# A change to a kernel

A Trainium2 kernel in raw Bass. Each change is traced through the code before it is run; then its result is given, and at the end why.

## The inputs

From the reference program:

~~~python
D_MODEL = 1024
BATCH = 1
SEQ = 512
DEPTH = 2
DEC_BATCH = 1
DEC_SEQ = 32
PAST_LEN = 512
CHUNK = 64
BAND_CHUNKS = 8
WINDOW_A = BAND_CHUNKS * CHUNK
HA = 8
DHA = 64
HB = 4
DHB = 64
HC = 4
DHC = 128
N_MEM = 256
REL_CLIP = 128
D_FF = 2816
QBLOCK = 128
D_MIX = HA * DHA + HB * 2 * DHB
D_IN = 3 * HA * DHA + 3 * HB * 2 * DHB
EPS = 1e-6
NEG_INF = -1e30
kernel_name = 'streaming_hybrid_band_diff_encoder'
_drawn_inputs = setup_inputs
def setup_inputs(seed: int = 0) -> dict:
    key = jax.random.key(seed)
    ks = jax.random.split(key, 21)
    def nrm(k, shape, scale):
        return jax.random.normal(k, shape, jnp.float32) * scale
    wa = min(WINDOW_A, PAST_LEN)
    return {
        'x_prompt': nrm(ks[0], (BATCH, SEQ, D_MODEL), 1.0),
        'x_sample': nrm(ks[1], (DEC_BATCH, DEC_SEQ, D_MODEL), 1.0),
        'mem_prompt': nrm(ks[2], (BATCH, N_MEM, D_MODEL), 1.0),
        'cache_a_k': nrm(ks[3], (DEPTH, DEC_BATCH, wa, HA, DHA), 1.0),
        'cache_a_v': nrm(ks[4], (DEPTH, DEC_BATCH, wa, HA, DHA), 1.0),
        'cache_b_k': nrm(ks[5], (DEPTH, DEC_BATCH, PAST_LEN, HB, 2, DHB), 1.0),
        'cache_b_v': nrm(ks[6], (DEPTH, DEC_BATCH, PAST_LEN, HB, 2 * DHB), 1.0),
        'cache_mem_k': nrm(ks[7], (DEPTH, DEC_BATCH, N_MEM, HC, DHC), 1.0),
        'cache_mem_v': nrm(ks[8], (DEPTH, DEC_BATCH, N_MEM, HC, DHC), 1.0),
        'norm_g': 1.0 + nrm(ks[9], (DEPTH, 8, D_MODEL), 0.05),
        'w_ffn_gu': nrm(ks[10], (DEPTH, 2, D_MODEL, 2 * D_FF), D_MODEL ** -0.5),
        'w_ffn_dn': nrm(ks[11], (DEPTH, 2, D_FF, D_MODEL), D_FF ** -0.5),
        'w_in': nrm(ks[12], (DEPTH, D_MODEL, D_IN), D_MODEL ** -0.5),
        'rel_bias': nrm(ks[13], (DEPTH, HA, 2 * REL_CLIP + 1), 0.1),
        'diff_lambda': nrm(ks[14], (DEPTH, 4, DHB), 0.1),
        'subln_g': 1.0 + nrm(ks[15], (DEPTH, 2 * DHB), 0.05),
        'w_out': nrm(ks[16], (DEPTH, D_MIX, D_MODEL), D_MIX ** -0.5),
        'mem_norm_g': 1.0 + nrm(ks[17], (DEPTH, D_MODEL), 0.05),
        'w_cq': nrm(ks[18], (DEPTH, D_MODEL, HC * DHC), D_MODEL ** -0.5),
        'w_ckv': nrm(ks[19], (DEPTH, D_MODEL, 2 * HC * DHC), D_MODEL ** -0.5),
        'w_co': nrm(ks[20], (DEPTH, HC * DHC, D_MODEL), (HC * DHC) ** -0.5),
    }
def setup_inputs(seed=0):
    import zlib
    import numpy as np
    out = dict(_drawn_inputs(seed))
    spreads = {}
    factors = {'rel_bias': 5.054}
    for name, (base, spread) in spreads.items():
        noise = np.random.default_rng([zlib.crc32(name.encode()), seed]).standard_normal(out[name].shape)
        drawn = base * np.exp(spread * noise) if base else spread * noise
        out[name] = __import__('jax').numpy.asarray(drawn.astype(out[name].dtype))
    for name, factor in factors.items():
        out[name] = (out[name] * factor).astype(out[name].dtype)
    return out
~~~

## The kernel

This version passes the check below. Parts that the changes do not touch are left out, as marked.

~~~python
import math
import numpy as np
import concourse.bass as bass
import concourse.mybir as mybir
F32 = mybir.dt.float32
F32R = mybir.dt.float32r
ACT = mybir.ActivationFunctionType
ALU = mybir.AluOpType
AX = mybir.AxisListType
DEPTH, D, DFF = 2, 1024, 2816
SEQ, SAMPLE, NMEM, PAST = 512, 32, 256, 512
T = SEQ + SAMPLE
H = T // 2
KD = D // 128
KF = DFF // 128
NT = SEQ // 128
# ... lines 17 to 46 left out
def rows_of(i):
    return 128 if i < NT else SAMPLE
def keys_of(unit):
# ... lines 50 to 69 stand in the diff
            for kind, tile in caches.get(t, []):
                uses.append(use("cache", of_kind=kind, tile=tile, cache=n["cache"]))
                n["cache"] += 1
            if t < len(units):
                u = units[t]
                u["unit"] = n["unit"]
# ... lines 76 to 85 stand in the diff
                    if u["kind"] != "C":
                        s["biased"] = n["biased"]
                        n["biased"] += 1
# ... lines 89 to 95 stand in the diff
                    u["combined"] = n["combined"]
                    n["combined"] += 1
                u["turn_copies"] = 2 if u["i"] == NT and u["kind"] != "C" else 1
                u["turned"] = n["turned"] + u["turn_copies"]
                n["turned"] += u["turn_copies"]
# ... lines 101 to 124 stand in the diff
    (y_prompt, y_sample, p_a_k, p_a_v, p_b_k, p_b_v, p_mem_k, p_mem_v,
     s_a_k, s_a_v, s_b_k, s_b_v) = outs
    at = [(16512 + 31) // 32 * 32]
    def place(name, shape, dtype=F32, offset=None):
        size = int(np.prod(shape[1:])) * 4
        if offset is None:
            offset = at[0]
            at[0] += (size + 31) // 32 * 32
        return nc.alloc_sbuf_tensor_at(name, shape, dtype, offset=offset)
    x = place("x", [128, KD, T])
# ... lines 135 to 140 stand in the diff
    w_lo = place("w_lo", [128, 2, DNB * 128], F32R)
    square = place("square", [128, 2, T])
    sumsq = place("sumsq", [128, T])
# ... lines 144 to 157 left out
    sub_gain = place("sub_gain", [128, 1])
# ... lines 159 to 167 stand in the diff
    meminv = place("meminv", [128, 2])
# ... lines 169 to 172 left out
    arena = at[0]
# ... lines 174 to 185 left out
    kc_t = place("kc_t", [128, 4, PAST])
# ... lines 187 to 192 left out
    probs = place("probs", [128, 4, T])
    probs_t = place("probs_t", [128, 2, 512])
    k_nat = place("k_nat", [128, NT + 1, 512], offset=k_nat_at)
    o_nat = place("o_nat", [128, 4, NT + 1, 128])
    y_mix = place("y_mix", [128, KD, T], offset=arena)
    qc = place("qc", [128, 4, T], offset=arena + KD * T * 4)
# ... lines 199 to 203 left out
    cmk_t = place("cmk_t", [128, 4, NMEM], offset=kc_t_at)
# ... lines 205 to 209 left out
    headsquare = place("headsquare", [128, 128], offset=fresh_at)
# ... lines 211 to 215 left out
    gains_nat = place("gains_nat", [18, D], offset=arena + 24576)
    sub_nat = place("sub_nat", [DEPTH, 128], offset=arena + 28672)
    lam_in = place("lam_in", [128, DEPTH, 4, 64], offset=arena + 29696)
# ... lines 219 to 226 stand in the diff
    flat = psum[:, :, :].rearrange("p b n -> p (b n)")
    rev_dram = nc.dram_tensor("bias_rev_dram", [16, 768], F32, kind="Internal").ap()
    tab_dram = nc.dram_tensor("bias_tab_dram", [16, 128, TABW], F32, kind="Internal").ap()
    def sem(name):
        return nc.alloc_semaphore(name)
# ... lines 232 to 253 left out
    tab_loaded = [sem(f"tab_loaded{s}") for s in range(2)]
# ... lines 255 to 261 stand in the diff
    mem_loaded, mem_sq, mem_root, mem_inv, mem_normed = [sem("mem_" + n) for n in ("loaded", "sq", "root", "inv", "normed")]
# ... lines 263 to 267 left out
    cross_tile, setup_vals, gains_now, rowinverted = sem("cross_tile"), sem("setup_vals"), sem("gains_now"), sem("rowinverted")
# ... lines 269 to 273 left out
    def tile_of(tensor, k):
        if isinstance(k, int):
            return tensor[:, k, :]
# ... lines 277 to 282 stand in the diff
    w_dn_v = w_ffn_dn.rearrange("l f (k p) n -> (l f) p k n", p=128)
# ... lines 284 to 286 left out
    w_cq_v = w_cq.rearrange("l (k p) n -> l p k n", p=128)
# ... lines 288 to 295 stand in the diff
            return split_lo, l * TOTAL["split"] + it["split"] + 1
        if it["of"]["kind"] == "C":
            return expd, l * TOTAL["expd"] + it["expd"] + 1
        return biased, l * TOTAL["biased"] + it["biased"] + 1
    def in_bank(g, m):
# ... lines 301 to 307 stand in the diff
    fl2 = lambda t: t.rearrange("l b t h m d -> l (b t) (h m d)")
# ... lines 309 to 311 left out
    def _(sp):
        def load(pair, slot, src, first=False, n=8):
            if not first:
                sp.wait_ge(w_hi_ready, 2 * pair + slot - 1)
                sp.wait_ge(w_lo_ready, 2 * pair + slot - 1)
                settled(sp)
            blocks = w_blocks(w_raw, slot, n).rearrange("p (k n) -> p k n", k=src.shape[1])
            sp.dma_start(blocks, src).then_inc(w_loaded[slot], 16)
# ... lines 320 to 338 left out
        v_cache = [fl(cache_a_v), fl(cache_b_v)]
# ... lines 340 to 353 stand in the diff
            base = l * PAIRS
# ... lines 355 to 357 left out
            sp.wait_ge(chunk_done, (l * PAIRS + AT_IN) * 2)
            load_cache_keys(l, 0, 0)
            load_cache_keys(l, 0, 1)
            sp.dma_start(vc[:, :, :], v_cache[0][l].rearrange("(k p) n -> p k n", p=128)).then_inc(vc_loaded, 16)
            sp.wait_ge(tab_masked, 16)
# ... lines 363 to 367 left out
            load_cache_keys(l, 0, 2)
            load_cache_keys(l, 0, 3)
            load_cache_keys(l, 1, 0)
            load_cache_keys(l, 1, 1)
            for h in range(2, 8):
                load_table(l, h)
            load_cache_keys(l, 1, 2)
            load_cache_keys(l, 1, 3)
            sp.wait_ge(values_done, l * TOTAL["unit"] + 8 * (NT + 1))
            sp.dma_start(vc[:, :, :], v_cache[1][l].rearrange("(k p) n -> p k n", p=128)).then_inc(vc_loaded, 16)
            sp.wait_ge(values_done, l * TOTAL["unit"] + 12 * (NT + 1))
            sp.wait_ge(v_stored, l * 64 + 64)
            sp.dma_start(mem[:, :, :], mem_prompt.rearrange("b (k p) d -> p (b k) d", p=128)).then_inc(mem_loaded, 16)
            sp.dma_start(cmk_nat[:, :, :], fl(cache_mem_k)[l].rearrange("(k p) n -> p k n", p=128)).then_inc(cmk_loaded, 16)
            sp.dma_start(cmv[:, :, :], fl(cache_mem_v)[l].rearrange("(k p) n -> p k n", p=128)).then_inc(cmv_loaded, 16)
# ... lines 383 to 394 left out
    def _(pool):
# ... lines 396 to 422 left out
        def store_keys(l, g, prompt, sample):
# ... lines 424 to 427 left out
            pool.dma_start(sample[l], k_nat[0:SAMPLE, NT, :]).then_inc(k_stored, 16)
        def store_values(l, g, prompt, sample):
# ... lines 430 to 434 left out
            pool.dma_start(sample[l], v_nat[0:SAMPLE, NT, g * 512:(g + 1) * 512]).then_inc(v_stored, 16)
        def pad_query(l, it):
            u, (side, place_) = it["of"], it["pad"]
            part = slice(64 * side, 64 * side + 64)
# ... lines 439 to 445 stand in the diff
        k_outs = [(fl(p_a_k), fl(s_a_k)), (fl2(p_b_k), fl2(s_b_k))]
        v_outs = [(fl(p_a_v), fl(s_a_v)), (fl(p_b_v), fl(s_b_v))]
        for l in range(DEPTH):
            store_keys(l, 0, *k_outs[0])
            store_values(l, 0, *v_outs[0])
# ... lines 451 to 457 stand in the diff
                        store_values(l, 1, *v_outs[1])
# ... lines 459 to 469 left out
    def _(pe):
        def turn(out, src):
            rows = src.shape[0]
            return pe.transpose(out, src, ident[0:rows, 0:rows])
        def chunk(pair, slot, bank, inputs, blocks, first, last, count=None):
# ... lines 475 to 481 left out
        def product(slot, b, bank, xs, start, stop, half=None):
# ... lines 483 to 491 left out
        def half_chunk(pair, slot, bank, inputs, blocks, half, first, last, before=None):
# ... lines 493 to 498 left out
        def token_sums(sums, half, bank, col):
            for i, start in enumerate(GROUPS):
                t = half * H + start
                mm = pe.matmul(psum[:, bank, col + i:col + i + 1], sums[:, t:t + 128], ones[:, 0:1], start=True, stop=True)
# ... lines 503 to 607 left out
            chunk(pair, 1, 2 * parity, h_in, range(DNB, KF), False, True).then_inc(chunk_done, 1)
# ... lines 609 to 617 stand in the diff
                            pe.wait_ge(cmk_loaded, l * 16 + 16)
                            src = cmk_nat[:, tile, :]
                        else:
# ... lines 621 to 639 stand in the diff
                    if u["kind"] == "B":
                        pe.wait_ge(combined, l * TOTAL["combined"] + u["combined"] + 1)
                    else:
                        pe.wait_ge(expd, l * TOTAL["expd"] + u["scores"][0]["expd"] + 1)
                    if u["unit"] == 0:
                        pe.wait_ge(nat_kept, l * 32 + 32)
                    if u["unit"] >= 2:
                        pe.wait_ge(turned_kept, l * TOTAL["turned"] + UNITS[u["unit"] - 2]["turned"])
# ... lines 648 to 650 left out
                    for k in range((n + 127) // 128):
                        keys = min(128, n - k * 128)
                        mm = turn(psum[0:keys, 4 + ub, k * rows:(k + 1) * rows], p[0:rows, k * 128:k * 128 + keys])
                    mm.then_inc(turned, 1)
                for u in step["value"]:
# ... lines 656 to 660 left out
                    if u["i"] == NT:
                        if u["kind"] == "C":
                            pe.wait_ge(cmv_loaded, l * 16 + 16)
                        else:
                            pe.wait_ge(vc_loaded, l * 32 + (16 if u["kind"] == "A" else 32))
                    tiles = (n + 127) // 128
                    tile = h // 2 if u["kind"] == "A" else h
                    for k in range(tiles):
                        keys = min(128, n - k * 128)
                        at_ = tile * 128 + (512 if u["kind"] == "B" else 0)
# ... lines 671 to 674 left out
                        else:
                            v = v_nat[0:keys, k, at_:at_ + 128]
                        mm = pe.matmul(psum[0:rows, 6 + ub, 0:128],
# ... lines 678 to 684 stand in the diff
            if u["kind"] == "C":
# ... lines 686 to 701 stand in the diff
        for k in range(KD):
            turn(psum[:, 4, k * 18:(k + 1) * 18], gains_nat[:, k * 128:(k + 1) * 128])
        turn(psum[:, 4, KD * 18:KD * 18 + 2], sub_nat[:, :]).then_inc(setup_t, 1)
        pe.wait_ge(x_loaded, 32)
        for k in range(KD):
            if k >= 2:
                pe.wait_ge(x_ready, k - 1)
            for i in range(NT + 1):
                mm = turn(slot_ap(k % 2, 128, rows_of(i), i * 128),
                          x_nat[0:rows_of(i), i, k * 128:(k + 1) * 128])
            mm.then_inc(x_turned, 1)
        pe.wait_ge(x_ready, KD)
        pe.wait_ge(setup_vals, 5)
        for l in range(DEPTH):
            base = l * PAIRS
            ffn(l, 0)
            def turn_fresh(g, m):
                index = g * 8 + m - 4
                pe.wait_ge(fresh_ready, l * 24 + g * 12 + m + 1)
                par = m % 2
                if not (isinstance(g, int) and g == 0 and m < 6):
                    pe.wait_ge(nat_kept, l * 32 + 2 * index - 2)
                for i in range(NT + 1):
                    mm = turn(flat[0:rows_of(i), 2048 + par * 1024 + i * 128:2048 + par * 1024 + i * 128 + 128],
# ... lines 726 to 752 left out
            for m in range(KD):
                if m >= 2:
                    pe.wait_ge(y_ready, y_count(l, 1, m - 2))
                if m in (5, 6):
                    pe.wait_ge(mem_normed, l * 2 + 2)
                    for k in range(4 * (m - 5), 4 * (m - 4)):
                        if k >= 4:
                            pe.wait_ge(m_lo_ready, l * 8 + k - 3)
                        for i in range(2):
                            mm = turn(psum[:, 4 + k % 4, i * 128:(i + 1) * 128], mem[:, i, k * 128:(k + 1) * 128])
# ... lines 763 to 771 left out
            for m in range(KD + 1):
# ... lines 773 to 780 left out
                if m >= 1:
# ... lines 782 to 785 left out
                    src = mk_t[:, t, :] if t < 4 else mv_t[:, t % 2, :]
                    for i in range(2):
                        mm = turn(psum[:, 2 + t % 2, i * 128:(i + 1) * 128], src[:, i * 128:(i + 1) * 128])
# ... lines 789 to 836 left out
    def _(act):
        def copy(out, src, scale=1.0):
            return act.activation(out, src, ACT.Copy, scale=scale)
        def cut_hi(pair, slot, first=False, n=8):
# ... lines 841 to 844 left out
        def keep_y(y, l, st, p, post, bank):
# ... lines 846 to 850 left out
            if half is None:
                src, sq, dst = banks(bank), two(square[:, m % 2, :]), two(y[:, m, :])
            else:
                src, sq, dst = psum[:, bank + half, 0:H], square[:, m % 2, cols], y[:, m, cols]
# ... lines 855 to 895 left out
        def ffn(l, f, post, gain):
# ... lines 897 to 928 left out
            more = l + 1 < DEPTH or f == 0
# ... lines 930 to 938 left out
                root_of_y(l, st, 1)
# ... lines 940 to 945 stand in the diff
                    rows, n, s = rows_of(u["i"]), keys_of(u), it["score"]
                    p = probs_at(it)[0:rows, 0:n]
                    if u["kind"] == "C":
# ... lines 949 to 960 stand in the diff
                            scale_table(l, 0)
                for u in step["turn"]:
                    ub, rows, n = u["unit"] % 2, rows_of(u["i"]), keys_of(u)
                    act.wait_ge(turned, l * TOTAL["unit"] + u["unit"] + 1)
                    if u["unit"] >= 2:
                        act.wait_ge(values_done, l * TOTAL["unit"] + u["unit"] - 1)
                    full = n // 128 * rows
                    copy(probs_t[:, ub, 0:full], psum[:, 4 + ub, 0:full]).then_inc(turned_kept, 1)
# ... lines 969 to 974 stand in the diff
        act.dma_start(x_nat[:, 0:NT, :], x_prompt.rearrange("b (i p) d -> p (b i) d", p=128)).then_inc(x_loaded, 16)
        act.dma_start(x_nat[0:SAMPLE, NT, :], x_sample[0]).then_inc(x_loaded, 16)
# ... lines 977 to 981 left out
        act.activation(lam_exp[:, :], lam_dot[:, :], ACT.Exp).then_inc(lam_exps, 1)
# ... lines 983 to 991 left out
        for l in range(DEPTH):
# ... lines 993 to 995 left out
            for g in range(2):
                for m in range(12):
# ... lines 998 to 1003 left out
                    if m < 8:
                        act.wait_ge(fresh_ready, l * 24 + g * 12 + m + 1)
                        copy(qk[:, g * 8 + m, :], fresh[:, m % 2, :], scale=0.125 if m < 4 else 1.0).then_inc(qk_kept, 1)
            warm(ACT.Exp)
# ... lines 1008 to 1013 stand in the diff
                    for i in range(2):
                        if i == 1:
                            act.wait_ge(mem_sq, l * 2 + 1)
                        act.activation(memsquare[:, :], mem[:, i, :], ACT.Square, accum_out=memsq[:, i:i + 1]).then_inc(mem_sq, 1)
                    act.wait_ge(mem_sq, l * 2 + 2)
                    act.activation(memroot[:, :], memsq[:, :], ACT.Sqrt, bias=eps[:, :], scale=1.0 / D).then_inc(mem_root, 1)
                if m in (5, 6):
                    for k in range(4 * (m - 5), 4 * (m - 4)):
                        act.wait_ge(mem_turned, l * 8 + k + 1)
                        act.activation(m_hi[:, k, :], psum[:, 4 + k % 4, 0:NMEM], ACT.Copy, scale=gains[:, k, 9:10]).then_inc(m_hi_ready, 1)
# ... lines 1024 to 1078 left out
    def _(dve):
        def stt(out, a, scalar, b, op0, op1):
            return dve.scalar_tensor_tensor(out=out, in0=a, scalar=scalar, in1=b, op0=op0, op1=op1)
        def cut_lo(pair, slot, n=8):
# ... lines 1083 to 1103 left out
        def update_half(l, st, y, half, gain, between=None, later=None):
# ... lines 1105 to 1108 left out
            for p in range(4):
# ... lines 1110 to 1112 left out
                into = x[:, 2 * p:2 * p + 2, cols]
# ... lines 1114 to 1145 left out
        def ffn(l, f, gain):
# ... lines 1147 to 1181 left out
            more = l + 1 < DEPTH or f == 0
# ... lines 1183 to 1195 left out
            update_half(l, st, y_ffn, 1, gain if more else None)
            if more:
                late_sums(q + 1, after)
# ... lines 1199 to 1241 stand in the diff
                dve.wait_ge(tab_loaded[head % 2], l * 64 + 16 * (head // 2 + 1))
            else:
                head = u["h"]
                dve.wait_ge(tab_scaled, l * 4 + head + 1)
            if it["before"]:
# ... lines 1247 to 1253 stand in the diff
            s0, s1 = (it["score"] for it in u["scores"])
            first, second = (probs_at(it) for it in u["scores"])
            rows, n = rows_of(u["i"]), keys_of(u)
# ... lines 1257 to 1266 stand in the diff
        def keep_nat(l, g, m):
            index, par = g * 8 + m - 4, m % 2
            if g == 1 and m == 4:
                dve.wait_ge(k_stored, l * 64 + 32)
            dve.wait_ge(fresh_turned, l * 16 + index + 1)
            into = k_nat[:, :, (m - 4) * 128:(m - 3) * 128] if m < 8 else \
                v_nat[:, :, g * 512 + (m - 8) * 128:g * 512 + (m - 7) * 128]
            src = flat[:, 2048 + par * 1024:2048 + par * 1024 + 640].rearrange("p (i n) -> p i n", n=128)
            dve.tensor_copy(into[:, 0:NT, :], src[:, 0:NT, :]).then_inc(nat_kept, 1)
            dve.tensor_copy(into[0:SAMPLE, NT, :], src[0:SAMPLE, NT, :]).then_inc(nat_kept, 1)
# ... lines 1277 to 1286 stand in the diff
            else:
                part = slice(0, 128)
# ... lines 1289 to 1302 stand in the diff
        dve.wait_ge(setup_loaded, 80)
        dve.tensor_copy(bias_rev[:, 511:767], bias_in[:, 256:0:-1]).then_inc(rev_ready, 1)
        dve.tensor_copy(bias_rev[:, 0:511], bias_in[:, 256:257].broadcast_to([16, 511])).then_inc(rev_ready, 1)
        for n in range(2 * DEPTH):
            if n:
                dve.wait_ge(lam_dots, n)
            dve.tensor_tensor_reduce(out=lam_prod[:, :], in0=lam_in[:, n // 2, 2 * (n % 2), :],
                                     in1=lam_in[:, n // 2, 2 * (n % 2) + 1, :], scale=1.0, scalar=0.0,
                                     op0=ALU.mult, op1=ALU.add, accum_out=lam_dot[:, n:n + 1]).then_inc(lam_dots, 1)
# ... lines 1312 to 1333 left out
        for l in range(DEPTH):
# ... lines 1335 to 1369 left out
            dve.reciprocal(headinv[:, :], headroot[:, :]).then_inc(head_inv, 1)
            dve.wait_ge(head_inv, l + 1)
            for h in range(4):
                inv = headinv[:, h * (NT + 1):(h + 1) * (NT + 1)].rearrange("p (i o) -> p i o", o=1)
                o = o_nat[:, h, 0:NT, :]
                dve.tensor_tensor(o, o, inv[:, 0:NT, :].broadcast_to([128, NT, 128]), ALU.mult).then_inc(head_normed, 1)
# ... lines 1376 to 1382 stand in the diff
                        dve.wait_ge(m_hi_ready, l * 8 + k + 1)
                        stt(m_lo[:, k, :], psum[:, 4 + k % 4, 0:NMEM], gains[:, k, 9:10], m_hi[:, k, :].bitcast(F32),
                            ALU.mult, ALU.subtract).then_inc(m_lo_ready, 1)
                add_y(l, 1, m)
                cut_lo(base + AT_OUT + m // 2 + 1, m % 2)
                if m == 2:
                    dve.wait_ge(mem_root, l + 1)
                    dve.reciprocal(meminv[:, :], memroot[:, :]).then_inc(mem_inv, 1)
                    dve.wait_ge(mem_inv, l + 1)
                    for i in range(2):
                        dve.tensor_scalar(mem[:, i, :], mem[:, i, :], meminv[:, i:i + 1], None, ALU.mult).then_inc(mem_normed, 1)
# ... lines 1394 to 1466 left out
def kernel(**inputs):
# ... lines 1468 to 1473 left out
    for name in _INS:
        a = _np.ascontiguousarray(inputs[name])
        arrays[f"in_{name}"] = a
        args.append(nc.dram_tensor(f"in_{name}", a.shape, _mybir.dt.from_np(a.dtype), kind="ExternalInput").ap())
    for i, shape in enumerate(_OUTS):
        args.append(nc.dram_tensor(f"out_{i}", shape, _mybir.dt.float32, kind="ExternalOutput").ap())
# ... lines 1480 to 1482 left out
~~~

## The check

Each version is built for the chip and then run in the instruction-level simulator with its race detector on. The run must end, and the outputs must be finite and agree with the reference within bounds. A version can fail by a data race, a semaphore race, a deadlock, NaN or inf, wrong values, a read of memory that it has not written, or a refusal by the build. The simulator fills memory that was never written with NaN and refuses most reads of bytes that still belong to an earlier tile.

## Change 1, to the kernel above

~~~diff
--- before.py
+++ after.py
@@ -50,20 +50,33 @@
     if unit["kind"] == "C":
         return NMEM
     return 128 * (unit["i"] + 1) if unit["i"] < NT else PAST + SAMPLE
+LAG = 3
+BANKS = 4
+PLACES = {"A": 6, "B": 10, "C": 6}
+ORDER = (0, 3, 1, 2, 4)
 def schedule():
-    n = {"slot": 0, "score": 0, "unit": 0, "biased": 0, "expd": 0, "turned": 0, "split": 0,
+    n = {"slot": 0, "use": 0, "score": 0, "unit": 0, "biased": 0, "expd": 0, "turned": 0, "split": 0,
          "cache": 0, "combined": 0}
-    slot_users = []
+    uses_all = []
+    in_bank = [None] * BANKS
     padded = ([], [])
     probs_owner = {}
     n_probs = {"A": 0, "B": 0, "C": 0}
-    def use(kind, **more):
-        it = {"use": kind, "slot": n["slot"], **more}
-        n["slot"] += 1
-        slot_users.append(it)
+    def use(kind, wide=1, **more):
+        if wide == 2 and n["slot"] % BANKS == BANKS - 1:
+            n["slot"] += 1
+        first = n["slot"] % BANKS
+        held = [in_bank[first + w] for w in range(wide)]
+        it = {"use": kind, "bank": first, "use_no": n["use"], **more}
+        it["frees"] = [h for i, h in enumerate(held) if h is not None and h not in held[:i]]
+        for w in range(wide):
+            in_bank[first + w] = it
+        n["slot"] += wide
+        n["use"] += 1
+        uses_all.append(it)
         return it
     def run(units, caches, outs_after):
-        turn_at = [t + 2 for t in range(len(units))]
+        turn_at = [t + LAG for t in range(len(units))]
         steps = []
         for t in range(turn_at[-1] + 3):
             uses = []
@@ -76,10 +89,11 @@
                 n["unit"] += 1
                 u["scores"] = []
                 for m in range(2 if u["kind"] == "B" else 1):
-                    s = use("score", of=u, map=m, score=n["score"], expd=n["expd"], unit_here=t)
+                    s = use("score", wide=2 if u["i"] == NT and u["kind"] != "C" else 1,
+                            of=u, map=m, score=n["score"], expd=n["expd"], unit_here=t)
                     n["score"] += 1
                     n["expd"] += 1
-                    s["place"] = n_probs[u["kind"]] % (6 if u["kind"] == "B" else 4)
+                    s["place"] = n_probs[u["kind"]] % PLACES[u["kind"]]
                     n_probs[u["kind"]] += 1
                     s["before"] = probs_owner.get(s["place"])
                     probs_owner[s["place"]] = u
@@ -89,7 +103,7 @@
                         side = u["h"] % 2 if u["kind"] == "A" else m
                         s["pad"] = (side, len(padded[side]) % 2)
                         s["pad_free"] = padded[side][-2] if len(padded[side]) >= 2 else None
-                        padded[side].append(s["slot"])
+                        padded[side].append(s["use_no"])
                     u["scores"].append(s)
                     uses.append(s)
                 if u["kind"] == "B":
@@ -101,24 +115,25 @@
             for last, tiles in outs_after.items():
                 if turn_at[last] + 2 == t:
                     for tile in tiles:
-                        uses.append(use("out", tile=tile, split=n["split"]))
+                        uses.append(use("out", wide=2, tile=tile, split=n["split"]))
                         n["split"] += 1
             steps.append({
                 "uses": uses,
                 "turn": [u for at_, u in zip(turn_at, units) if at_ == t],
                 "value": [u for at_, u in zip(turn_at, units) if at_ + 1 == t],
+                "valued": [u for at_, u in zip(turn_at, units) if at_ + 2 == t],
             })
         return steps
-    a = [{"kind": "A", "h": h, "i": i} for h in range(8) for i in range(NT + 1)]
-    b = [{"kind": "B", "h": h, "i": i} for h in range(4) for i in range(NT + 1)]
-    c = [{"kind": "C", "h": h, "i": i} for h in range(4) for i in range(NT + 1)]
+    a = [{"kind": "A", "h": h, "i": i} for h in range(8) for i in ORDER]
+    b = [{"kind": "B", "h": h, "i": i} for h in range(4) for i in ORDER]
+    c = [{"kind": "C", "h": h, "i": i} for h in range(4) for i in ORDER]
     per = NT + 1
-    own = run(a + b, {0: [("A", k) for k in range(4)], len(a): [("B", k) for k in range(4)]},
+    own = run(a + b, {k: [("A", k)] for k in range(4)} | {20 + 4 * k: [("B", k)] for k in range(4)},
               {2 * per * p + 2 * per - 1: [p] for p in range(4)} | {len(a + b) - 1: [4, 5, 6, 7]})
     own_count = dict(n)
-    cross = run(c, {0: [("C", k) for k in range(2)]}, {per * h + per - 1: [h] for h in range(4)})
-    return own, cross, n, own_count, slot_users, a + b + c
-OWN, CROSS, TOTAL, OWN_COUNT, SLOT_USERS, UNITS = schedule()
+    cross = run(c, {k: [("C", k)] for k in range(2)}, {per * h + per - 1: [h] for h in range(4)})
+    return own, cross, n, own_count, uses_all, a + b + c
+OWN, CROSS, TOTAL, OWN_COUNT, USES, UNITS = schedule()
 def build(nc, x_prompt, x_sample, mem_prompt, cache_a_k, cache_a_v, cache_b_k, cache_b_v,
           cache_mem_k, cache_mem_v, norm_g, w_ffn_gu, w_ffn_dn, w_in, rel_bias, diff_lambda,
           subln_g, w_out, mem_norm_g, w_cq, w_ckv, w_co, *outs):
@@ -135,6 +150,9 @@
     u_hi = place("u_hi", [128, KD, T], F32R)
     u_lo_at = at[0]
     u_lo = place("u_lo", [128, KD, T], F32R)
+    u_hi_at = u_lo_at - KD * T * 4
+    kcb_t = place("kcb_t", [128, 4, PAST], offset=u_hi_at + 4 * T * 4)
+    probs_more = place("probs_more", [128, 4, T], offset=u_lo_at + 4 * T * 4)
     y_ffn = place("y_ffn", [128, KD, T], offset=u_lo_at)
     w_raw = place("w_raw", [128, 2, DNB * 128])
     w_hi = place("w_hi", [128, 2, DNB * 128], F32R)
@@ -159,9 +177,9 @@
     neglam = place("neglam", [128, 1])
     headsq = place("headsq", [128, 4 * (NT + 1)])
     masktile_at = at[0]
-    negmax = place("negmax", [128, 8])
-    rowsum = place("rowsum", [128, 8])
-    rowinv = place("rowinv", [128, 8])
+    negmax = place("negmax", [128, 16])
+    rowsum = place("rowsum", [128, 16])
+    rowinv = place("rowinv", [128, 16])
     mapscale = place("mapscale", [128, 4])
     memsq = place("memsq", [128, 2])
     memroot = place("memroot", [128, 2])
@@ -219,8 +237,8 @@
     lam_prod = place("lam_prod", [128, 64], offset=arena + 32768)
     lam_dot = place("lam_dot", [128, 2 * DEPTH], offset=arena + 33280)
     lam_exp = place("lam_exp", [128, 2 * DEPTH], offset=arena + 33536)
-    bias_in = place("bias_in", [16, 257], offset=arena + 104448)
-    bias_rev = place("bias_rev", [16, 767], offset=arena + 105504)
+    bias_in = place("bias_in", [16, 257], offset=arena + 34816)
+    bias_rev = place("bias_rev", [16, 767], offset=arena + 104448)
     masktile = place("masktile", [64, 64], offset=masktile_at)
     y_nat = place("y_nat", [128, 2, D], offset=arena)
     psum = nc.alloc_psum_tensor("psum", [128, 8, 512], F32)
@@ -255,7 +273,7 @@
     tab_scaled = sem("tab_scaled")
     slot_ready, biased, expd, combined = sem("slot_ready"), sem("biased"), sem("expd"), sem("combined")
     split_hi, split_lo, cache_kept = sem("split_hi"), sem("split_lo"), sem("cache_kept")
-    rowmax, negated, inverted = sem("rowmax"), sem("negated"), sem("inverted")
+    negated, inverted = sem("negated"), sem("inverted")
     mapscaled = sem("mapscaled")
     turned, turned_kept, values_done, o_kept = sem("turned"), sem("turned_kept"), sem("values_done"), sem("o_kept")
     head_sq, head_root, head_inv, head_normed = sem("head_sq"), sem("head_root"), sem("head_inv"), sem("head_normed")
@@ -277,6 +295,8 @@
         return tensor[:, bass.ds(k, 1), :].rearrange("p o n -> p (o n)")
     def banks(b, n=H):
         return psum[:, b:b + 2, 0:n]
+    def bank_ap(bank, rows, n, start=0):
+        return flat[0:rows, bank * 512 + start:bank * 512 + start + n]
     def slot_ap(slot, rows, n, start=0):
         return flat[0:rows, slot * 1024 + start:slot * 1024 + start + n]
     w_gu_v = w_ffn_gu.rearrange("l f (k p) n -> (l f) p k n", p=128)
@@ -288,8 +308,7 @@
     w_co_v = w_co.rearrange("l (k p) n -> l p k n", p=128)
     def w_blocks(ring, slot, n=8):
         return ring[:, slot, 0:n * 128]
-    def slot_free(index, l):
-        it = SLOT_USERS[index]
+    def bank_free(it, l):
         if it["use"] == "cache":
             return cache_kept, l * TOTAL["cache"] + it["cache"] + 1
         if it["use"] == "out":
@@ -301,7 +320,10 @@
         return 6 if (g, m) == (0, 2) else 2 * (m % 2)
     CQ_BANK = (0, 2, 4, 2)
     def probs_at(it):
-        return probs[:, it["place"], :] if it["place"] < 4 else square[:, it["place"] - 4, :]
+        place_ = it["place"]
+        if place_ < 4:
+            return probs[:, place_, :]
+        return square[:, place_ - 4, :] if place_ < 6 else probs_more[:, place_ - 6, :]
     def settled(engine):
         engine.sem_inc(passed)
     fl = lambda t: t.rearrange("l b t h d -> l (b t) (h d)")
@@ -340,14 +362,14 @@
         def load_cache_keys(l, g, k):
             index = g * 4 + k
             if index >= 2:
-                sp.wait_ge(slot_ready, l * TOTAL["slot"] + cache_slot[index - 2] + 1)
+                sp.wait_ge(slot_ready, l * TOTAL["use"] + cache_use[index - 2] + 1)
             sp.dma_start(kc_nat[:, k % 2, :], k_cache[g][l][bass.ds(k * 128, 128), :]
                            ).then_inc(kc_loaded[k % 2], 16)
         def load_table(l, h):
             if h >= 2:
                 sp.wait_ge(biased, l * TOTAL["biased"] + (h - 1) * (NT + 1))
             sp.dma_start(table[:, h % 2, :], tab_dram[l * 8 + h]).then_inc(tab_loaded[h % 2], 16)
-        cache_slot = [it["slot"] for it in SLOT_USERS if it["use"] == "cache"]
+        cache_use = [it["use_no"] for it in USES if it["use"] == "cache"]
         for s in range(2):
             load(0, s, w_gu_v[0][:, :, s * DFF:s * DFF + 128], first=True)
         for l in range(DEPTH):
@@ -439,7 +461,7 @@
             tile = u["h"] // 2 if u["kind"] == "A" else 8 + u["h"]
             rows = rows_of(u["i"])
             if it["pad_free"] is not None:
-                pool.wait_ge(slot_ready, l * TOTAL["slot"] + it["pad_free"] + 1)
+                pool.wait_ge(slot_ready, l * TOTAL["use"] + it["pad_free"] + 1)
                 settled(pool)
             pool.tensor_copy(q_pad[part, side, place_, 0:rows], qk[part, tile, u["i"] * 128:u["i"] * 128 + rows]
                              ).then_inc(q_padded, 1)
@@ -451,7 +473,7 @@
             store_keys(l, 1, *k_outs[1])
             pool.wait_ge(qk_kept, l * 16 + 16)
             settled(pool)
-            for it in SLOT_USERS:
+            for it in USES:
                 if "pad" in it:
                     pad_query(l, it)
                     if it["biased"] == 5:
@@ -609,9 +631,9 @@
         def attention(l, steps):
             for step in steps:
                 for it in step["uses"]:
-                    slot = it["slot"] % 2
-                    if it["slot"] >= 2:
-                        pe.wait_ge(*slot_free(it["slot"] - 2, l))
+                    bank = it["bank"]
+                    for held in it["frees"]:
+                        pe.wait_ge(*bank_free(held, l))
                     if it["use"] == "cache":
                         tile, width = it["tile"], 128
                         if it["of_kind"] == "C":
@@ -621,19 +643,19 @@
                             pe.wait_ge(kc_loaded[tile % 2], l * 64 + 32 * (it["of_kind"] == "B") + 16 * (tile // 2 + 1))
                             src = kc_nat[:, tile % 2, :]
                         for m in range(4):
-                            mm = turn(slot_ap(slot, 128, 128, m * 128), src[:, m * 128:(m + 1) * 128])
+                            mm = turn(bank_ap(bank, 128, 128, m * 128), src[:, m * 128:(m + 1) * 128])
                     elif it["use"] == "out":
                         if it["tile"] >= 4:
                             pe.wait_ge(head_normed, l * 8 + 2 * (it["tile"] - 3))
-                        elif it["slot"] < OWN_COUNT["slot"]:
+                        elif it["use_no"] < OWN_COUNT["use"]:
                             pe.wait_ge(o_kept, l * TOTAL["unit"] + 2 * (NT + 1) * (it["tile"] + 1))
                         else:
                             pe.wait_ge(o_kept, l * TOTAL["unit"] + OWN_COUNT["unit"] + (NT + 1) * (it["tile"] + 1))
                         for i in range(NT + 1):
-                            mm = turn(slot_ap(slot, 128, rows_of(i), i * 128),
+                            mm = turn(bank_ap(bank, 128, rows_of(i), i * 128),
                                       o_nat[0:rows_of(i), it["tile"] % 4, i, :])
                     else:
-                        mm = score(l, it, slot)
+                        mm = score(l, it, bank)
                     mm.then_inc(slot_ready, 1)
                 for u in step["turn"]:
                     ub, rows = u["unit"] % 2, rows_of(u["i"])
@@ -678,7 +700,7 @@
                                        probs_t[0:keys, ub, k * rows:(k + 1) * rows], v,
                                        start=k == 0, stop=k == tiles - 1)
                     mm.then_inc(values_done, 1)
-        def score(l, it, slot):
+        def score(l, it, bank):
             u = it["of"]
             h, i = u["h"], u["i"]
             rows, frames = rows_of(i), slice(i * 128, i * 128 + rows_of(i))
@@ -686,16 +708,16 @@
                 if i == NT:
                     pe.wait_ge(cache_kept, l * TOTAL["cache"] + TOTAL["cache"])
                 keys = (mk_t if i < NT else cmk_t)[:, h, :]
-                return pe.matmul(slot_ap(slot, rows, NMEM), qc[:, h, frames], keys, start=True, stop=True)
+                return pe.matmul(bank_ap(bank, rows, NMEM), qc[:, h, frames], keys, start=True, stop=True)
             tile, base, cached = (h // 2, 0, 4) if u["kind"] == "A" else (h, 8, 8)
             pe.wait_ge(q_padded, l * TOTAL["biased"] + it["biased"] + 1)
             q = q_pad[:, it["pad"][0], it["pad"][1], 0:rows]
             k = qk[:, base + 4 + tile, :]
             if i < NT:
-                return pe.matmul(slot_ap(slot, rows, keys_of(u)), q, k[:, 0:keys_of(u)], start=True, stop=True)
+                return pe.matmul(bank_ap(bank, rows, keys_of(u)), q, k[:, 0:keys_of(u)], start=True, stop=True)
             pe.wait_ge(cache_kept, l * TOTAL["cache"] + cached)
-            pe.matmul(slot_ap(slot, rows, PAST), q, kc_t[:, tile, :], start=True, stop=True)
-            return pe.matmul(slot_ap(slot, rows, SAMPLE, PAST), q, k[:, SEQ:T], start=True, stop=True)
+            pe.matmul(bank_ap(bank, rows, PAST), q, (kc_t if u["kind"] == "A" else kcb_t)[:, tile, :], start=True, stop=True)
+            return pe.matmul(bank_ap(bank, rows, SAMPLE, PAST), q, k[:, SEQ:T], start=True, stop=True)
         pe.wait_ge(iden, 2)
         pe.wait_ge(consts, 4)
         pe.wait_ge(setup_loaded, 80)
@@ -940,6 +962,8 @@
         def attention(l, steps):
             for step in steps:
                 for it in step["uses"]:
+                    if it["use"] == "out" and it["tile"] < 4:
+                        out_high(l, it)
                     if it["use"] != "score":
                         continue
                     u = it["of"]
@@ -949,12 +973,12 @@
                         act.wait_ge(negated, l * 20 + it["unit_here"] + 1)
                         if it["before"]:
                             act.wait_ge(turned, l * TOTAL["unit"] + it["before"]["unit"] + 1)
-                        act.activation(p, slot_ap(it["slot"] % 2, rows, n), ACT.Exp, bias=negmax[0:rows, s % 8:s % 8 + 1],
-                                       accum_out=rowsum[0:rows, s % 8:s % 8 + 1]).then_inc(expd, 1)
+                        act.activation(p, bank_ap(it["bank"], rows, n), ACT.Exp, bias=negmax[0:rows, s % 16:s % 16 + 1],
+                                       accum_out=rowsum[0:rows, s % 16:s % 16 + 1]).then_inc(expd, 1)
                     else:
                         act.wait_ge(biased, l * TOTAL["biased"] + it["biased"] + 1)
-                        act.activation(p, p, ACT.Exp, bias=negmax[0:rows, s % 8:s % 8 + 1], scale=-1.0,
-                                       accum_out=rowsum[0:rows, s % 8:s % 8 + 1]).then_inc(expd, 1)
+                        act.activation(p, p, ACT.Exp, bias=negmax[0:rows, s % 16:s % 16 + 1], scale=-1.0,
+                                       accum_out=rowsum[0:rows, s % 16:s % 16 + 1]).then_inc(expd, 1)
                         if u["kind"] == "B" and u["i"] == 0 and it["map"] == 0 and u["h"] < 3:
                             scale_table(l, u["h"] + 1)
                         if u["kind"] == "A" and u["i"] == 0 and u["h"] == 7:
@@ -969,6 +993,20 @@
                     if n % 128:
                         copy(probs_t[0:n % 128, ub, full:full + rows], psum[0:n % 128, 4 + ub, full:full + rows]
                              ).then_inc(turned_kept, 1)
+                for u in step["valued"]:
+                    if u["kind"] == "B":
+                        head_square(l, u)
+        def head_square(l, u):
+            i, h, rows = u["i"], u["h"], rows_of(u["i"])
+            act.wait_ge(o_kept, l * TOTAL["unit"] + u["unit"] + 1)
+            if u["combined"]:
+                act.wait_ge(head_sq, l * 20 + u["combined"])
+            act.activation(headsquare[0:rows, :], o_nat[0:rows, h, i, :], ACT.Square,
+                           accum_out=headsq[0:rows, h * (NT + 1) + i:h * (NT + 1) + i + 1]).then_inc(head_sq, 1)
+        def out_high(l, it):
+            tile = it["tile"]
+            act.wait_ge(slot_ready, l * TOTAL["use"] + it["use_no"] + 1)
+            copy(u_hi[:, tile, :], bank_ap(it["bank"], 128, T), scale=sub_gain[:, :] if tile >= 4 else 1.0).then_inc(split_hi, 1)
         def scale_table(l, h):
             act.wait_ge(biased, l * TOTAL["biased"] + (7 * 5 if h == 0 else 40 + 10 * (h - 1)))
             copy(table[:, h % 2, :], dist[:, :], scale=-SLOPES[h]).then_inc(tab_scaled, 1)
@@ -1008,6 +1046,8 @@
             attention(l, OWN)
             act.wait_ge(head_sq, l * 20 + 20)
             act.activation(headroot[:, :], headsq[:, :], ACT.Sqrt, bias=eps[:, :], scale=1.0 / 128).then_inc(head_root, 1)
+            for it in OWN[-1]["uses"]:
+                out_high(l, it)
             for m in range(KD):
                 if m == 2:
                     act.wait_ge(mem_loaded, l * 16 + 16)
@@ -1199,43 +1239,37 @@
         def attention(l, steps):
             for t, step in enumerate(steps):
                 for it in step["uses"]:
-                    slot = it["slot"] % 2
                     if it["use"] == "score":
-                        bias(l, it, slot)
+                        bias(l, it)
                     elif it["use"] == "cache":
-                        dve.wait_ge(slot_ready, l * TOTAL["slot"] + it["slot"] + 1)
-                        into = (cmk_t if it["of_kind"] == "C" else kc_t)[:, :, it["tile"] * 128:(it["tile"] + 1) * 128]
-                        dve.tensor_copy(into, slot_ap(slot, 128, 512).rearrange("p (m n) -> p m n", m=4)).then_inc(cache_kept, 1)
-                    elif it["tile"] < 4:
-                        out_tile(l, it, slot)
+                        keys = {"A": kc_t, "B": kcb_t, "C": cmk_t}[it["of_kind"]]
+                        dve.wait_ge(slot_ready, l * TOTAL["use"] + it["use_no"] + 1)
+                        dve.tensor_copy(keys[:, :, it["tile"] * 128:(it["tile"] + 1) * 128],
+                                        bank_ap(it["bank"], 128, 512).rearrange("p (m n) -> p m n", m=4)).then_inc(cache_kept, 1)
                 for u in steps[t + 1]["turn"] if t + 1 < len(steps) else []:
                     if u["kind"] == "B":
                         combine(l, u)
                 for u in step["value"]:
                     keep_values(l, u)
-        def out_tile(l, it, slot):
+                for it in step["uses"]:
+                    if it["use"] == "out" and it["tile"] < 4:
+                        out_low(l, it)
+        def out_low(l, it):
             tile = it["tile"]
-            dve.wait_ge(slot_ready, l * TOTAL["slot"] + it["slot"] + 1)
-            src = slot_ap(slot, 128, T)
-            if tile >= 4:
-                dve.tensor_scalar(u_hi[:, tile, :], src, sub_gain[:, :], None, ALU.mult).then_inc(split_hi, 1)
-            else:
-                dve.tensor_copy(u_hi[:, tile, :], src).then_inc(split_hi, 1)
+            src = bank_ap(it["bank"], 128, T)
             dve.wait_ge(split_hi, l * TOTAL["split"] + it["split"] + 1)
             high = u_hi[:, tile, :].bitcast(F32)
             if tile >= 4:
                 stt(u_lo[:, tile, :], src, sub_gain[:, :], high, ALU.mult, ALU.subtract).then_inc(split_lo, 1)
             else:
                 dve.tensor_tensor(u_lo[:, tile, :], src, high, ALU.subtract).then_inc(split_lo, 1)
-        def bias(l, it, slot):
+        def bias(l, it):
             u, s = it["of"], it["score"]
             rows, n = rows_of(u["i"]), keys_of(u)
-            col = slice(s % 8, s % 8 + 1)
-            dve.wait_ge(slot_ready, l * TOTAL["slot"] + it["slot"] + 1)
+            col = slice(s % 16, s % 16 + 1)
+            dve.wait_ge(slot_ready, l * TOTAL["use"] + it["use_no"] + 1)
             if u["kind"] == "C":
-                dve.reduce_max(negmax[0:rows, col], slot_ap(slot, rows, n), AX.X).then_inc(rowmax, 1)
-                dve.wait_ge(rowmax, l * 20 + it["unit_here"] + 1)
-                dve.tensor_scalar(negmax[0:rows, col], negmax[0:rows, col], -1.0, None, ALU.mult).then_inc(negated, 1)
+                dve.reduce_max(negmax[0:rows, col], bank_ap(it["bank"], rows, n), AX.X, negate=True).then_inc(negated, 1)
                 return
             if u["kind"] == "A":
                 head = u["h"]
@@ -1247,7 +1281,7 @@
                 dve.wait_ge(turned, l * TOTAL["unit"] + it["before"]["unit"] + 1)
             settled(dve)
             start = PAST - 128 * u["i"]
-            dve.tensor_tensor_reduce(out=probs_at(it)[0:rows, 0:n], in0=slot_ap(slot, rows, n),
+            dve.tensor_tensor_reduce(out=probs_at(it)[0:rows, 0:n], in0=bank_ap(it["bank"], rows, n),
                                      in1=table[0:rows, head % 2, start:start + n], scale=-1.0, scalar=3e38,
                                      op0=ALU.add, op1=ALU.min, accum_out=negmax[0:rows, col]).then_inc(biased, 1)
         def combine(l, u):
@@ -1257,10 +1291,10 @@
             c = l * TOTAL["combined"] + u["combined"]
             par = u["combined"] % 2
             dve.wait_ge(expd, l * TOTAL["expd"] + u["scores"][1]["expd"] + 1)
-            dve.reciprocal(rowinv[0:rows, s1 % 8:s1 % 8 + 1], rowsum[0:rows, s1 % 8:s1 % 8 + 1]).then_inc(inverted, 1)
+            dve.reciprocal(rowinv[0:rows, s0 % 16:s0 % 16 + 2], rowsum[0:rows, s0 % 16:s0 % 16 + 2]).then_inc(inverted, 1)
             dve.wait_ge(inverted, c + 1)
-            stt(mapscale[0:rows, par:par + 1], rowsum[0:rows, s0 % 8:s0 % 8 + 1], neglam[0:rows, :],
-                rowinv[0:rows, s1 % 8:s1 % 8 + 1], ALU.mult, ALU.mult).then_inc(mapscaled, 1)
+            stt(mapscale[0:rows, par:par + 1], rowsum[0:rows, s0 % 16:s0 % 16 + 1], neglam[0:rows, :],
+                rowinv[0:rows, s1 % 16:s1 % 16 + 1], ALU.mult, ALU.mult).then_inc(mapscaled, 1)
             dve.wait_ge(mapscaled, c + 1)
             stt(first[0:rows, 0:n], second[0:rows, 0:n], mapscale[0:rows, par:par + 1],
                 first[0:rows, 0:n], ALU.mult, ALU.add).then_inc(combined, 1)
@@ -1277,10 +1311,11 @@
         def keep_values(l, u):
             i, h, s = u["i"], u["h"], u["scores"][0]["score"]
             rows = rows_of(i)
-            col = slice(s % 8, s % 8 + 1)
+            col = slice(s % 16, s % 16 + 1)
             dve.wait_ge(values_done, l * TOTAL["unit"] + u["unit"] + 1)
-            dve.reciprocal(rowinv[0:rows, col], rowsum[0:rows, col]).then_inc(rowinverted, 1)
-            dve.wait_ge(rowinverted, l * TOTAL["unit"] + u["unit"] + 1)
+            if u["kind"] != "B":
+                dve.reciprocal(rowinv[0:rows, col], rowsum[0:rows, col]).then_inc(rowinverted, 1)
+                dve.wait_ge(rowinverted, l * 60 + (u["unit"] if u["kind"] == "A" else u["unit"] - 20) + 1)
             if u["kind"] == "A":
                 part = slice(64 * (h % 2), 64 * (h % 2) + 64)
                 out = o_nat[0:rows, h // 2, i, part]
@@ -1289,14 +1324,6 @@
                 out = o_nat[0:rows, h, i, :]
             dve.tensor_scalar(out, psum[0:rows, 6 + u["unit"] % 2, part], rowinv[0:rows, col], None,
                               ALU.mult).then_inc(o_kept, 1)
-            if u["kind"] == "B":
-                dve.wait_ge(o_kept, l * TOTAL["unit"] + u["unit"] + 1)
-                n = u["combined"]
-                if n:
-                    dve.wait_ge(head_sq, l * 20 + n)
-                dve.tensor_tensor_reduce(out=headsquare[0:rows, :], in0=out, in1=out, scale=1.0, scalar=0.0,
-                                         op0=ALU.mult, op1=ALU.add,
-                                         accum_out=headsq[0:rows, h * (NT + 1) + i:h * (NT + 1) + i + 1]).then_inc(head_sq, 1)
         for s in range(2):
             cut_lo(0, s)
         dve.memset(headsq[:, :], 1.0).then_inc(setup_done, 1)
@@ -1376,7 +1403,7 @@
                 o = o_nat[0:SAMPLE, h, NT, :]
                 dve.tensor_scalar(o, o, headinv[0:SAMPLE, h * (NT + 1) + NT:(h + 1) * (NT + 1)], None, ALU.mult).then_inc(head_normed, 1)
             for it in OWN[-1]["uses"]:
-                out_tile(l, it, it["slot"] % 2)
+                out_low(l, it)
             for m in range(KD):
                 if m in (5, 6):
                     for k in range(4 * (m - 5), 4 * (m - 4)):
~~~

### Trace

1. The hunks in order.
 - `schedule()`: four one-bank places, wide uses of two banks, `use_no`, `frees`, `LAG = 3`, `PLACES` 6/10/6, unit order (0,3,1,2,4), a "valued" list, cache uses spread over steps (A at 0..3, B at 20, 24, 28, 32, C at 0, 1).
 - Placement: `kcb_t` over `u_hi` tiles 4.., `probs_more` over `u_lo` tiles 4..; `negmax`, `rowsum`, `rowinv` widen to 16; `bias_in`, `bias_rev` move.
 - Semaphores: `rowmax` goes; `bank_ap`, `bank_free` and a three-way `probs_at` come.
 - SP: the cache key wait counts `TOTAL["use"]` and `cache_use`. Pool: pad waits by `use_no`.
 - PE: waits on `frees`, addresses by `bank_ap`; B sample scores read `kcb_t`.
 - ACT: gains `out_high` and `head_square`; columns modulo 16.
 - DVE: `out_low`, negated `reduce_max`, a paired reciprocal in `combine`, no `rowinverted` for B, no square of heads.

2. Banks. A wide use with slot%4 == 3 skips one, so `first` is at most 2 and `held` indexes at most 3. First trips: cache A0 in bank 0, unit 0 in bank 1, cache A1 in bank 2, unit 1 (i=3, 512 columns, exactly 2 KiB) in bank 3, cache A2 in bank 0 with `frees` = [cache A0]. A wide score spans 544 columns as two matmuls, 512 in the first bank and 32 in the second, so each stays in one bank. For `out`, transposes land at 128-column offsets, the last at 512, in the second bank. Does `h not in held[:i]` recurse through `of` and `scores`? Identity is tried first, and distinct uses differ at `bank` or `use_no` before `of` is reached. Closed.

3. Do four banks suffer from the projections' last outputs? The last projection output sits in banks 2-3. `turn_fresh` has PE wait `fresh_ready` up to m = 11 before attention, so those banks have been evacuated. For CROSS the lines just before attention are left out, and no verdict rests on them.

4. Overlays. `u_hi` takes 8*544*4 = 17408 bytes, a multiple of 32, so `u_lo_at - KD*T*4` is its start. `kcb_t` takes 8192 bytes of the 8704 in tiles 4..7; `probs_more` takes exactly 8704. DVE writes `kcb_t` after `slot_ready` of a PE transpose that follows the projections, and matmuls complete in program order by the Trainium skill's TensorE page, so earlier reads of `u_hi` are finished. Tiles 4..7 are rewritten by `out_high` only after the final `out` uses, past every B score. For `probs_more`, the `u_lo` writes of tiles 4..7 wait `split_hi`, which follows `slot_ready`, which follows all turns. No race here.

5. Columns. A uses 40 scores, so B's `s0` is even and `s0 % 16 + 2` never passes 16. `rowinverted` counts 40 for A and 20 for C per layer; C's unit 60 gives 60-20+1 = 41. The counts agree. B's `keep_values` reads the `rowinv` column of `s0`, which `combine` now writes in the pair; that write is waited on through `inverted`.

6. Places. A unit t reuses the place of unit t-6, turned at step t-3; B unit t reuses that of unit t-5, turned at step t-2. Both turns are earlier in PE order, so DVE's wait on `turned` is reachable. Place 4 and 5 in A and C are `square`; its earlier readers feed the norm that feeds the projections, so the scores come after them.

7. Cache key loads on SP. The buffer `kc_nat` has two halves, and the queue order in the printed lines is (0,0), (0,1), values, (0,2), (0,3), (1,0), (1,1), then `for h in range(2, 8): load_table(l, h)`, then (1,2), (1,3). Indices 4 and 5 wait for cache uses 2 and 3, at steps 2 and 3, which PE reaches. Steps 20 and 24 then find their keys: tile 0 needs `kc_loaded[0]` at 32+16 = 48, its third load, and tile 1 likewise on the other semaphore.

8. Does the loop of tables hold up (1,2)? `load_table` has `sp.wait_ge(biased, l * TOTAL["biased"] + (h - 1) * (NT + 1))`. With NT+1 = 5: h=2 waits 5, h=6 waits 25, h=7 waits 30. The load (1,2) stands behind the wait for 30 on the same SP queue.

9. When does PE need (1,2)? The B dictionary gives `20 + 4*k`, so tile 2 is used at step 28. In `run`, the cache use is appended before the score of the same step. PE executes `pe.wait_ge(kc_loaded[0], 32 + 16 * (2 // 2 + 1))`, that is 64 in layer 0. Loads on `kc_loaded[0]` are (0,0), (0,2), (1,0), (1,2): 64 needs the fourth, which is (1,2).

10. What has `biased` reached at that point? Each A unit adds one, and unit t belongs to step t. Units 0..27 have been scored by PE before step 28, so `biased` can reach 28 at most. Unit 28's `bias` waits for its `slot_ready`, produced by a PE score behind the blocked cache transpose. SP needs 30. So SP waits for units 28 and 29, they wait for PE, and PE waits for the DMA that SP has not issued.

11. Could another path supply the missing counts? `biased` is incremented only at the end of `bias`, for kinds A and B. The other queues cannot issue (1,2); the printed call site is SP alone. Before the change all B cache uses stood at step 40, after 40 biased units, so a wait for 30 was always met. The SP order is unchanged by the diff. The circle is complete in layer 0 and needs no timing chance.

12. Remaining places, briefly. ACT's `head_square` waits `o_kept` for its input and `head_sq` for the shared scratch. `out_low` runs after `keep_values` in the same step and waits `split_hi`, whose `out_high` needs only PE. `bias_in` ends at arena+35844 and `bias_rev` at arena+107516; `lam_exp` ends well below 34816. `values_done` of 40 for B's values would be met at step 43, before use at 48.

13. Forecast: the memory and bank accesses close where their lines are printed, while the wait in steps 8 to 10 is a certain three-way circle at step 28 of layer 0's own attention. The run should stop there, before any output of attention is complete.

Verdict before the run: it deadlocks (chance of passing: 3 in 100).

### Result

The version deadlocked.

~~~text
DeadlockException: Deadlock detected!
simulate(): machine quiescent with 16 timeline(s) still parked — deadlock:
  Core 0: PE waits for SP, SP waits for DVE, DVE waits for PE.
  The program has branches, so an instruction said to be still to come may never run.
  Core 0: PE is stuck at I-4665 (Matmult, kernel.py:495): kc_loaded0 (Sem151) is 48 and must be >= 64. SP I-281 (DMACopy, kernel.py:366) would add 16, but comes 1 instruction after I-279, where SP is stuck; 4 more instructions would add to it.
  Core 0: SP is stuck at I-279 (DMACopy, kernel.py:371): biased (Sem158) is 28 and must be >= 30. DVE I-22076 (ISA, kernel.py:1284) would add 1, but comes 4 instructions after I-18744, where DVE is stuck; 131 more inst
~~~

## Trying a fix

Steps 8 to 10 found this fault: PE holds at `kc_loaded0` 48 of 64, SP at `biased` 28 of 30, and DVE waits for PE; the message is cut after DVE. The last two key loads must leave SP before the table wait that needs units 28 and 29.

~~~diff
--- before.py
+++ after.py
@@ -393,7 +393,7 @@
             load_cache_keys(l, 1, 1)
             for h in range(2, 8):
+                if h >= 6:
+                    load_cache_keys(l, 1, h - 4)
                 load_table(l, h)
-            load_cache_keys(l, 1, 2)
-            load_cache_keys(l, 1, 3)
             sp.wait_ge(values_done, l * TOTAL["unit"] + 8 * (NT + 1))
             sp.dma_start(vc[:, :, :], v_cache[1][l].rearrange("(k p) n -> p k n", p=128)).then_inc(vc_loaded, 16)
~~~

Load (1, 2) now waits only for the cache use at step 20, behind table 5's wait for 20; (1, 3) waits for step 24, behind table 6's wait for 25. Steps 28 and 32 find their keys, and tables 6 and 7 still precede units 30 and 35. Semaphore totals stay. The remaining risk is a second fault in B, the cross part or layer 1, which the stop at step 28 hid. Chance of passing: 77 in 100.

The patched version passed the check.

The run confirms the new load order and the counts up to the end of both layers in the simulator; the patched version was not run on a chip. The patch cures the fault and takes back no line of the change.

The cause says "The last two key loads must leave SP before the table wait". Only (1, 2) must: (1, 3) is needed at step 32, when 32 units can be biased. Tables 6 and 7 now stand behind the uses at steps 20 and 24. Moving (1, 2) alone was another place to mend; no run tested it.

## Why change 1 failed

The deciding rule is counting in the code: a wait in a queue holds back every load behind it, so its count must be reachable without any work that stands behind a consumer's wait for those loads. The late B cache uses protected this SP order before the change. A chip was not run, but the waits are unsatisfiable there too, which the Trainium skill's page on debugging hangs names as a usual cause of a hang.

The trace in hindsight. The forecast was right, and steps 8 to 10 decided it.

Step 6 is false where it says "B unit t reuses that of unit t-5" and "Both turns are earlier in PE order". For the first B units the owners are A units. Unit 41's second map takes place 3, owned by unit 39 (39 % 6 = 3), which is turned at step 42, after the scores of units 41 and 42. It stays reachable because unit 42's scores need only the banks of unit 40, and the patched version keeps it.

Step 13 is false where it says "before any output of attention is complete". The `out` uses of tiles 0 and 1 stand at steps 14 and 24, before the stop at step 28.

Step 3 left the CROSS entry to lines left out. The failing run settles the SP circle; for the overlays and banks closed in steps 2 to 5 there is the passing run of the patched version, which shares them.

To carry over. When a change moves the consumer of a load to an earlier step, take every wait standing before that load on its issuing queue and check that its count can be reached by work that does not stand behind the consumer at the new step.
